# A change to a kernel

A Trainium2 kernel in raw Bass. Each change is traced through the code before it is run; then its result is given, and at the end why.

## The inputs

From the reference program:

~~~python
D_MODEL = 1024
BATCH = 1
SEQ = 512
DEPTH = 1
N_Q_HEADS = 16
N_KV_HEADS = 4
HEAD_DIM = 64
WINDOW = 128
ATTN_BLOCK = 128
ROPE_THETA = 500000.0
ROPE_DIM = HEAD_DIM // 4
HGRN_HEADS = 8
HGRN_DK = 128
HGRN_DV = 128
HGRN_CHUNK = 64
D_FF = 2816
ATTN_WIDTH = N_Q_HEADS * HEAD_DIM
KV_WIDTH = N_KV_HEADS * HEAD_DIM
HGRN_KWIDTH = HGRN_HEADS * HGRN_DK
HGRN_VWIDTH = HGRN_HEADS * HGRN_DV
IN_WIDTHS = (ATTN_WIDTH, KV_WIDTH, KV_WIDTH, HGRN_KWIDTH, HGRN_KWIDTH, HGRN_VWIDTH, HGRN_VWIDTH, D_MODEL, D_MODEL)
D_IN = sum(IN_WIDTHS)
DEEPNORM_ALPHA = (2 * DEPTH) ** 0.25
DEEPNORM_BETA = (8 * DEPTH) ** -0.25
LN_EPS = 1e-5
RMS_EPS = 1e-6
NEG_INF = -1e30
_first_inputs = first_inputs
_narrow_inputs = first_inputs
MIX_WIDTH = D_MODEL // 2
N_BRANCH = 4
EPS = 1e-6
RWKV_HEAD_DIM = 64
RWKV_HEADS = MIX_WIDTH // RWKV_HEAD_DIM
RWKV_DECAY_LORA = 64
RWKV_A_LORA = 64
RWKV_G_LORA = 128
RWKV_DECAY_SCALE = 0.6065306597
RWKV_GN_EPS = 64e-5
GLA_HEADS = 4
GLA_DV = MIX_WIDTH
def setup_inputs(seed=0):
    out = dict(first_inputs(seed))
    for name, value in second_inputs(seed + 1).items():
        if name != "x":
            out[name + "_2"] = value
    for name, value in third_inputs(seed + 2).items():
        if name != "x":
            out[name + "_3"] = value
    return out
def setup_inputs(seed=0):
    import zlib
    import numpy as np
    out = dict(_drawn_inputs(seed))
    spreads = {}
    factors = {'mlstm_i_bias_2': 200.0,
     'gm_ln_g_3': 25.336,
     'gm_ln_b_3': 27.659,
     'gm_b_s_3': 25.994,
     'fox_b_f_3': 46.544,
     'final_norm_g_3': 21.509,
     'ffn_norm_g_3': 3.215,
     'ffn_conv_b_3': 3.1,
     'fox_w_qkvf_3': 8.0,
     'fox_w_o_3': 8.0}
    for name, (base, spread) in spreads.items():
        noise = np.random.default_rng([zlib.crc32(name.encode()), seed]).standard_normal(out[name].shape)
        drawn = base * np.exp(spread * noise) if base else spread * noise
        out[name] = __import__('jax').numpy.asarray(drawn.astype(out[name].dtype))
    for name, factor in factors.items():
        out[name] = (out[name] * factor).astype(out[name].dtype)
    return out
~~~

## The kernel

This version passes the check below. Parts that the changes do not touch are left out, as marked.

~~~python
from contextlib import ExitStack
import math
import numpy as np
import concourse.bass as bass
from concourse import mybir
F32 = mybir.dt.float32
F32R = mybir.dt.float32r
ACT = mybir.ActivationFunctionType
ALU = mybir.AluOpType
AX_X = mybir.AxisListType.X
P = 128
S = 512
TT = S // P
D = 1024
DT = D // P
# ... lines 16 to 38 left out
    for base in (0, 64):
# ... lines 40 to 45 left out
        block = (s // (2 * half)) == (t // (2 * half))
# ... lines 47 to 53 left out
    for base in (0, 8, 64, 72):
# ... lines 55 to 81 left out
LINE = 128
def room(nc, stack, name, shape, dtype):
    t = stack.enter_context(nc.sbuf_tensor(name, shape, dtype))
    fill = -((4 * math.prod(shape[1:]) + 31) // 32 * 32) % LINE // 4
    if fill:
        stack.enter_context(nc.sbuf_tensor(f"{name}_fill", [P, fill], dtype))
    return t
class Stage:
# ... lines 90 to 98 left out
    def sb(self, name, shape, dtype=F32):
        return room(self.nc, self.stack, f"{self.name}_{name}", shape, dtype)
    def ps(self, name, shape):
        return self.stack.enter_context(self.nc.psum_tensor(f"{self.name}_{name}", shape, F32))
    def sem(self, name):
        self.sems.append(self.stack.enter_context(self.nc.semaphore(f"{self.name}_{name}")))
        return self.sems[-1]
class InOrder:
    def __init__(self, eng, sem):
        self.eng, self.sem, self.base, self.n = eng, sem, 0, 0
# ... lines 109 to 117 left out
        self.sem, self.names = sem, names.split()
        assert len(set(self.names)) == len(self.names)
    def wait(self, eng, name, r=0):
# ... lines 121 to 130 left out
        self.sem, self.even = sem, names.split()
# ... lines 132 to 135 left out
    def wait(self, eng, name, r=0):
# ... lines 137 to 145 left out
def tile_cols(k):
    return slice(k * P, (k + 1) * P)
class Ctx:
    def __init__(self, nc, table, column, ring):
        self.nc, self.table, self.column, self.ring = nc, table, column, ring
    def tab(self, name, part=P):
        at, width = TABLE_AT[name]
        return self.table[0:part, at:at + width]
    def col(self, name, i=0, n=1):
        at = COLUMN_AT[name] + i
# ... lines 156 to 158 left out
        self.hi, self.lo = of or (make(f"{name}_hi", shape, F32R), make(f"{name}_lo", shape, F32R))
        self.value = self.hi.bitcast(F32) if hasattr(self.hi, "bitcast") else self.hi[:].bitcast(F32)
# ... lines 161 to 163 left out
    def comes(self, sem, base, step=1):
# ... lines 165 to 171 left out
class Ring:
    RAW, SLOTS = 2, 3
    LOADED, READY = 4, 2
    def __init__(self, nc, stack):
        self.nc = nc
        self.raw = stack.enter_context(nc.sbuf_tensor("w_raw", [P, self.RAW, D], F32))
        self.hi = stack.enter_context(nc.sbuf_tensor("w_hi", [P, self.SLOTS, D], F32R))
        self.lo = stack.enter_context(nc.sbuf_tensor("w_lo", [P, self.SLOTS, D], F32R))
        self.hi_value = self.hi[:, :, :].bitcast(F32)
        self.landed = [stack.enter_context(nc.semaphore(f"w_landed{j}")) for j in range(self.RAW)]
        self.rounded, self.parted, self.used = (stack.enter_context(nc.semaphore(f"w_{n}")) for n in ("rounded", "parted", "used"))
        self.sources, self.taken, self.base, self.end = [], 0, 0, 0
    def add(self, source):
        s = self.taken
        if s < len(self.sources):
            assert repr(self.sources[s]) == repr(source), (s, self.sources[s], source)
        else:
            self.sources.append(source)
        self.taken += 1
        return s
    def follow(self, sources):
        assert self.taken == len(self.sources)
        self.base, self.end = self.end, self.taken
        self.sources.extend(sources)
        self.first_load, self.last_load = self.base + (self.LOADED if self.base else 0), self.end + len(sources)
        self.first_part, self.last_part = self.base + (self.READY if self.base else 0), self.end + (self.READY if sources else 0)
    def clear(self):
        for sem in (*self.landed, self.rounded, self.parted, self.used):
            self.nc.gpsimd.sem_clear(sem)
    def load(self, sp, s):
        if s < self.first_load or s >= self.last_load:
            return
        source = self.sources[s]
        if s >= self.RAW:
            sp.wait_ge(self.parted, s - self.RAW + 1)
        sp.dma_start(self.raw[:, s % self.RAW, 0:source.shape[-1]], source).then_inc(self.landed[s % self.RAW], 16)
# ... lines 208 to 220 left out
    def round(self, act, s):
        if self.mine(s):
            raw, hi, _, _ = self.views(s)
            self.wait_room(act, s)
            act.activation(hi, raw, ACT.Copy).then_inc(self.rounded, 1)
    def rest(self, eng, s):
        if self.mine(s):
            raw, _, lo, value = self.views(s)
# ... lines 229 to 239 left out
    def parts(self, pool):
        for s in range(self.first_part, self.last_part):
            raw, hi, _, _ = self.views(s)
            self.wait_room(pool, s)
            pool.tensor_copy(hi, raw).then_inc(self.rounded, 1)
            self.rest(pool, s)
    def products(self, pe, s, out, x, kt, ks, k0=0, start=True, stop=True, fresh=False):
        slot = s % self.SLOTS
# ... lines 248 to 257 left out
class Ahead:
    def __init__(self, st, c, x, w_d, n, inbox, banks, bias=None):
        self.c, self.x, self.n, self.ring = c, x, n, c.ring
        self.inbox, self.banks, self.bias = inbox, banks, bias or {}
        self.per = len(inbox)
        self.moved = st.sem("moved")
        self.pieces = {}
    def add(self, r, m, source):
        self.pieces[r, m] = self.ring.add(source)
# ... lines 267 to 284 left out
    def move(self, act, r, m):
        act.wait_ge(self.ring.used, self.pieces[r, m] + 1)
        bank = self.banks[m % len(self.banks)]
        if m in self.bias:
            act.activation(self.inbox[m], bank, ACT.Identity, bias=self.bias[m](r)).then_inc(self.moved, 1)
        else:
# ... lines 291 to 306 stand in the diff
        ident_r, masks_r = st.sb("ident_r", [P, P], F32R), st.sb("masks_r", [P, 2, P], F32R)
        top, nmax, rsum, esink, rinv = (st.sb(n, [P, units]) for n in ("top", "nmax", "rsum", "esink", "rinv"))
        sc, tr, o, pj = st.ps("sc", [P, 3, S]), st.ps("tr", [P, 2, S]), st.ps("o", [P, S]), st.ps("pj", [P, 2, S])
# ... lines 310 to 318 stand in the diff
        c.ring.follow(following)
        fetch = {3: 0, 6: 1, 7: 2} if group == 1 else {3: 0, 7: 1, 11: 2, 15: 3}
        halves = [slice(64 * h, 64 * h + 64) for h in range(2)]
        def unit(u):
            return u // 8, u % 8 // 2, u % 2
        with nc.Block() as block:
            @block.sync
            def _(sp):
                c.ring.load_from(sp, c.ring.base)
            @block.tensor
            def _(pe):
                pe.wait_ge(masked, 3)
                def body(p, first, last_round):
                    if rope:
                        ahead.landed(pe, p, group)
                        if not first:
# ... lines 335 to 346 stand in the diff
                    for t in range(TT):
                        last = pe.transpose(tr[:, 1, tile_cols(t)], box[:, group + 1, tile_cols(t)], c.tab("ident"))
                    last.then_inc(vturned, 1)
                    if not last_round:
                        for share in range(2):
# ... lines 352 to 359 stand in the diff
                            pe.wait_ge(exped, units * p + u - 2)
                        elif not first:
                            pe.wait_ge(exped, units * p)
                        k0, n = spans[i][0] * P, len(spans[i]) * P
                        pe.matmul(sc[:, u % 3, 0:n], qz[:, 2 * g + h, tile_cols(i)], kk[:, h % keys, k0:k0 + n], start=True, stop=False)
                        if rope and i:
                            pe.matmul(sc[:, u % 3, 0:P], ident_r[:, :], masks_r[:, 1, :], start=False, stop=False)
                        pe.matmul(sc[:, u % 3, n - P:n], ident_r[:, :], masks_r[:, 0, :], start=False,
                                  stop=True).then_inc(scored, 1)
                    for u in range(3):
                        scores(u)
                    pe.wait_ge(v_ready, 2 * (p + 1))
                    for u in range(units):
# ... lines 373 to 379 left out
                            last = pe.transpose(tr[:, u % 2, tile_cols(b)], prob[:, u % 2, tile_cols(b)], c.tab("ident"))
# ... lines 381 to 383 left out
                        if h:
                            pe.wait_ge(copied, units * p + u + 1)
                            if i == 0 and not (first and g == 0):
                                pe.wait_ge(stored, group * p + g)
                            n = len(spans[i])
                            for b2 in range(2):
                                for b in range(n):
                                    last = pe.matmul(o[:, tile_cols(i)], vz[:, b2, spans[i][b], :],
                                                     probT[:, (u - 1 + b2) % 4, tile_cols(b)],
                                                     start=b2 == 0 and b == 0, stop=b2 == 1 and b == n - 1)
                            last.then_inc(weighed, 1)
                each_round(pairs, body)
            @block.gpsimd
            def _(pool):
# ... lines 398 to 404 stand in the diff
                    if not first:
                        act.wait_ge(scored, units * p)
                        act.wait_ge(weighed, units // 2 * p)
                    if not rope:
                        ahead.landed(act, p)
                        for m in range(2 * group):
# ... lines 411 to 421 stand in the diff
                                       ACT.Copy).then_inc(v_ready, 1)
                    if sinks is not None:
                        q(act.activation(sink[:, :], sinks(2 * group * p, 2 * group), ACT.Copy))
                    def exps(u):
                        g, i, h = unit(u)
                        n = len(spans[i]) * P
                        act.wait_ge(maxed, units * p + u + 1)
                        if sinks is not None:
                            q(act.activation(esink[:, u:u + 1], sink[:, 2 * g + h:2 * g + h + 1], ACT.Exp, bias=nmax[:, u:u + 1]))
                        if not first or u >= 2:
                            act.wait_ge(transposed, units * p + u - 1)
                        act.activation(prob[:, u % 2, 0:n], sc[:, u % 3, 0:n], ACT.Exp, scale=scale,
                                       bias=nmax[:, u:u + 1], accum_out=rsum[:, u:u + 1]).then_inc(exped, 1)
                    def copies(u):
                        n = len(spans[unit(u)[1]]) * P
                        act.wait_ge(transposed, units * p + u + 1)
                        if not first or u >= 4:
                            act.wait_ge(weighed, units // 2 * p + u // 2 - 1)
                        act.activation(probT[:, u % 4, 0:n], tr[:, u % 2, 0:n], ACT.Copy).then_inc(copied, 1)
                    def store(g):
                        act.wait_ge(weighed, units // 2 * p + 4 * (g + 1))
                        if not first or g:
                            act.wait_ge(parted, group * p + g)
                        act.activation(out[:, :], o[:, :], ACT.Copy).then_inc(stored, 1)
# ... lines 446 to 461 left out
            def _(dve):
                dve.memset(qz[:, :, :], 0.0).then_inc(zeroed, 1)
                dve.memset(vz[:, :, :, :], 0.0).then_inc(zeroed, 1)
                dve.memset(kk[:, :, :], 0.0).then_inc(zeroed, 1)
                dve.tensor_copy(ident_r[:, :], c.tab("ident")).then_inc(masked, 1)
# ... lines 467 to 489 stand in the diff
                            dve.wait_ge(scored, units * p)
                        for m in range(group + 1):
                            dve.wait_ge(turned, (group + 1) * p + m + 1)
                            q(dve.tensor_tensor(rq[:, :], sc[:, 2 - m, :], c.tab("sin"), ALU.mult))
                            q(dve.tensor_tensor(box[:, m, :], box[:, m, :], c.tab("cos"), ALU.mult))
                            if m < group:
                                for half, n in zip(halves, (2 * m, 2 * m + 1)):
                                    last = dve.tensor_tensor(qz[half, n, :], box[half, m, :], rq[half, :], ALU.add)
                                    last.then_inc(q_ready, 1)
                                dve.wait_ge(q_ready, 2 * group * p + 2 * m + 2)
                            else:
                                dve.tensor_tensor(kk[:, 0, :], box[:, m, :], rq[:, :], ALU.add).then_inc(k_ready, 1)
                    def maxima(u):
# ... lines 503 to 508 left out
                        else:
                            q(dve.tensor_scalar(top[:, u:u + 1], top[:, u:u + 1], scale,
                                                sinks(2 * group * p + 2 * g + h), ALU.mult, ALU.max))
                            dve.tensor_scalar(nmax[:, u:u + 1], top[:, u:u + 1], -1.0, None, ALU.mult).then_inc(maxed, 1)
                    def normalise(u):
                        n = len(spans[unit(u)[1]]) * P
                        dve.wait_ge(exped, units * p + u + 1)
                        if sinks is not None:
                            q(dve.tensor_tensor(rsum[:, u:u + 1], rsum[:, u:u + 1], esink[:, u:u + 1], ALU.add))
                        q(dve.reciprocal(rinv[:, u:u + 1], rsum[:, u:u + 1]))
                        dve.tensor_scalar(prob[:, u % 2, 0:n], prob[:, u % 2, 0:n], rinv[:, u:u + 1], None,
                                          ALU.mult).then_inc(normed, 1)
# ... lines 521 to 528 stand in the diff
                            store(group * p + u // 8 - 1)
                        normalise(u)
                        if u + 2 < units:
                            maxima(u + 2)
# ... lines 533 to 538 stand in the diff
    q(act.activation(u, v, ACT.Abs))
    q(act.activation(u, u, ACT.Exp, scale=-1.0))
    return act.activation(u, u, ACT.Ln, bias=1.0)
def causal_conv(dve, q, out, pad, taps, weight, bias, done=None):
    q(dve.tensor_scalar(out, pad[:, 0:S], weight(0), bias, ALU.mult, ALU.add))
    for i in range(1, taps):
        last = dve.scalar_tensor_tensor(out, pad[:, i:i + S], weight(i), out, ALU.mult, ALU.add)
# ... lines 546 to 555 left out
    def wait(self, eng, name, r, i=None):
        i = self.per[name] - 1 if i is None else i
        eng.wait_ge(self.sems[name], r * self.per[name] + i + 1)
def rwkv(c, name, x, w_d, up_d, y, lora, keep, kept, spare, gate_d, part_out, pad, following):
    nc = c.nc
    with Stage(nc, name) as st:
# ... lines 562 to 572 left out
        landed, achain, chain, pre, stowed, zeroed = (st.sem(n) for n in ("landed", "achain", "chain", "pre", "stowed", "zeroed"))
# ... lines 574 to 580 left out
        ring, gate_left = c.ring, st.sem("gate_left")
        ahead = Ahead(st, c, x, w_d, 4, [pad[:, n, 1:] for n in range(3)], [b[7][:, :]])
        beside = {}
# ... lines 584 to 600 left out
            def _(sp):
                sp.dma_start(up[:, :, :, :], up_d.rearrange("r p n f -> p r n f")).then_inc(landed, 16)
                sp.dma_start(kept, keep).then_inc(stowed, 16)
                ring.load_from(sp, ring.base)
                sp.wait_ge(stowed, 16)
# ... lines 606 to 636 left out
                            last = pe.transpose(b[out][:, tile_cols(t)], src[:, tile_cols(t)], c.tab("ident"))
# ... lines 638 to 642 left out
                            last = pe.transpose(b[3 * h][:, tile_cols(t)], inv[:, h, t, :], c.tab("ident"))
# ... lines 644 to 852 left out
                        ev.done(dve.tensor_tensor(inv[:, h, :, :], wide("ident"), level[:, h, :, :], ALU.subtract), "inv0")
# ... lines 854 to 916 left out
                    ev.done(dve.tensor_tensor(y.lo[:, p, :], kn[:, :], y.value[:, p, :], ALU.subtract), "stored")
# ... lines 918 to 920 left out
    def __init__(self, c, st, on_pool=False):
        self.c, self.st, self.ring, self.on_pool = c, st, c.ring, on_pool
        self.acc, self.stat = st.ps("acc", [P, self.BANKS, S]), st.ps("stat", [P, 2, S])
        self.done = st.sem("done")
        self.achain, self.dchain = st.sem("achain"), st.sem("dchain")
# ... lines 926 to 941 left out
        self.first, self.n = flow.tiles, len(tiles)
        flow.tiles += len(tiles)
        self.pieces, self.banks, self.freed, self.ends = [], [], [], []
        for t, pieces in enumerate(tiles):
# ... lines 946 to 954 left out
    def sem(self, name):
        return self.flow.st.sem(f"{self.name}_{name}")
    def acc(self, t, bank=0):
        return self.flow.acc[:, self.banks[t][bank], :]
    def tensor(self, pe, after=None):
# ... lines 960 to 996 left out
    def __init__(self, flow, name, w_d, x, hidden, n, gate, together=1):
# ... lines 998 to 1011 left out
    def __init__(self, flow, name, w_d, x, hidden, n, rs, pad, gate, conv, gate_w, gate_b, val_w=None, val_b=None):
        super().__init__(flow, name, [[Piece(part, x, w_d[t, :, part, :], DT) for part in range(2)] for t in range(n)])
        self.hidden, self.rs, self.pad, self.gate, self.conv = hidden, rs, pad, gate, conv
# ... lines 1015 to 1076 left out
    def __init__(self, flow, name, w_d, src, kt, x, alpha, total, squares, sq, landed=None):
# ... lines 1078 to 1100 left out
    def __init__(self, flow, name, before, x, rs, small, g, b, pair=None, squares=None, sq=None):
        self.flow, self.name, self.before, self.x, self.pair, self.rs, self.small = flow, name, before, x, pair, rs, small
        self.g, self.b, self.squares, self.sq = g, b, squares, sq
        self.first = flow.tiles
# ... lines 1105 to 1107 left out
        self.stated, self.msq, self.varied, self.rooted, self.centred, self.scaled, self.normed, self.hid, self.squared, self.summed = (
            flow.st.sem(f"{name}_{n}") for n in
            ("stated", "msq", "varied", "rooted", "centred", "scaled", "normed", "hid", "squared", "summed"))
# ... lines 1111 to 1165 left out
    def __init__(self, flow, name, w_d, src, kt, x, squares, sq, g=None, pair=None, gf=None, squares_f=None, landed=None):
# ... lines 1167 to 1212 left out
    def __init__(self, flow, name, before, squares, rs, count, width=D):
        self.flow, self.before, self.squares, self.rs, self.count, self.width = flow, before, squares, rs, count, width
# ... lines 1215 to 1230 left out
        self.flow, self.before, self.r1, self.rs = flow, before, r1, rs
# ... lines 1232 to 1245 left out
        f, r1, rs = self.flow, self.r1, self.rs
# ... lines 1247 to 1257 left out
        self.flow, self.x, self.n, self.rs, self.g, self.pair, self.tmp = flow, x, n, rs, g, pair, tmp
        self.first = flow.tiles
# ... lines 1260 to 1279 left out
    def __init__(self, flow, name, w_d, x, n, out, rs=None, tmp=None, func=None, together=1):
        super().__init__(flow, name, [row_pieces(0, x, w_d[t], DT) for t in range(n)], together)
        self.rs, self.out, self.tmp, self.func, self.made = rs, out, tmp, func, self.sem("made")
# ... lines 1283 to 1310 left out
        self.hid, self.parted = flow.st.sem(f"{name}_hid"), flow.st.sem(f"{name}_parted")
# ... lines 1312 to 1318 left out
class Values:
    CHUNKS, PIECES = 4, 4
    def __init__(self, flow, name, w_d, x, rs, column, v, rows):
        self.flow, self.x, self.rs, self.column, self.v, self.rows = flow, x, rs, column, v, rows
        self.first, self.s0, self.banks, self.freed = flow.tiles, flow.ring.taken, [], []
# ... lines 1324 to 1333 left out
        self.made, self.gelued, self.turned, self.placed = (
            flow.st.sem(f"{name}_{n}") for n in ("made", "gelued", "turned", "placed"))
# ... lines 1336 to 1341 left out
            last = pe.transpose(f.stat[:, 1, tile_cols(t)], self.rs[:, tile_cols(t)], f.c.tab("ident"))
        last.then_inc(self.turned, 1)
    def place(self, dve):
        dve.wait_ge(self.turned, 1)
        first = self.flow.stat[:, 1, :].rearrange("p (t f) -> p t f", t=TT)[:, :, 0:1]
        dve.tensor_copy(self.column[:, :, :], first).then_inc(self.placed, 1)
    def tensor(self, pe, after=None):
        f, ring = self.flow, self.flow.ring
# ... lines 1350 to 1393 left out
        self.flow, self.v, self.rows, self.u, self.ws, self.bs = flow, v, rows, u, ws, bs
# ... lines 1395 to 1411 left out
    def load(self, sp, bs_d, ws_d, free):
        sp.wait_ge(self.flow.done, free)
        for h in range(2):
            sp.dma_start(self.bs[h], bs_d[:, 4 * h:4 * h + 4, :]).then_inc(self.landed, 16)
            sp.dma_start(self.ws[h], ws_d[:, 4 * h:4 * h + 4, :]).then_inc(self.landed, 16)
# ... lines 1417 to 1622 left out
    def sem(self, name):
        return self.side.st.sem(f"{self.name}_{name}")
# ... lines 1625 to 1702 left out
class Chunked(Branch):
# ... lines 1704 to 1720 left out
    TOGETHER = 1
    def rows(self, h):
        return slice(0, P) if self.TOGETHER == 1 else slice(64 * (h % 2), 64 * (h % 2) + 64)
# ... lines 1724 to 1859 left out
class Gla(Chunked):
    LOG, RATE, TOGETHER = ACT.Copy, 1.0 / 16, 2
# ... lines 1862 to 2059 left out
    def place(self, i):
        return (3 * (i % 2), 1, 2)
    def scores(self, b, j):
        at = S - P if j == 3 else 0
        return b[(1, 2, 3, 2)[j]][:, at:at + S - j * P]
# ... lines 2065 to 2131 left out
    def picks(self, dve, i):
        for h in range(2):
            pick_row(dve, self.c, self.pick[:, h, :], 2 * i + 8 + h).then_inc(self.picked, 1)
# ... lines 2135 to 2187 left out
        def place(name, make):
            with ExitStack() as s:
                return make(lambda n, shape: room(nc, s, f"{name}_{n}", shape, F32))
# ... lines 2191 to 2236 left out
            def _(sp):
                gla.sync(sp, a["gla_fup"])
                c.ring.load_from(sp, c.ring.base)
            @block.tensor
            def _(pe):
                lanes.tensor_move(pe, b)
                side.tensor(pe, first * DT)
                lanes.tensor_turn(pe, b)
                lanes.tensor_ends(pe, b)
                gla.tensor(pe, b)
                ml.tensor(pe, b)
                sd.tensor(pe, b)
            @block.gpsimd
            def _(pool):
                c.ring.parts(pool)
            @block.scalar
            def _(act):
                q = InOrder(act, achain)
                side.scalar(act, 1)
                lanes.scalar(act, q, b)
                side.scalar(act, first - 1)
                gla.scalar(act, q, b)
                ml.scalar(act, q, b, gla)
                sd.scalar(act, q, b, ml)
# ... lines 2261 to 2304 left out
            def _(sp):
                c.ring.load_from(sp, c.ring.base)
            @block.tensor
            def _(pe):
                side.tensor(pe, first * DT)
                hg.tensor(pe, b)
            @block.gpsimd
            def _(pool):
                c.ring.parts(pool)
            @block.scalar
            def _(act):
                q = InOrder(act, achain)
                hg.scalar_first(act)
                side.scalar(act, first)
                hg.scalar(act, q, b)
            @block.vector
            def _(dve):
                q = InOrder(dve, dchain)
                hg.vector_first(dve, q)
                hg.zero(dve)
                side.vector(dve, q, first)
                hg.vector(dve, q, b)
# ... lines 2327 to 2342 left out
            def _(sp):
                ring.load(sp, 0)
                ring.load(sp, 1)
                for n in range(4):
                    sp.dma_start(x[:, 2 * n:2 * n + 2, :], a["x"][:, 2 * n:2 * n + 2, :]).then_inc(x_landed[n], 16)
                for s in (2, 3):
                    ring.load(sp, s)
                sp.dma_start(c.table[:, :], a["table"]).then_inc(landed, 16)
                sp.dma_start(c.column[:, :], a["column"]).then_inc(landed, 16)
                ring.load_from(sp, 4)
            @block.tensor
            def _(pe):
                up.tensor(pe)
                down.tensor(pe)
                pe.wait_ge(landed, 32)
                ln.tensor(pe)
                first.tensor(pe)
# ... lines 2360 to 2406 left out
            def _(sp):
                c.ring.load_from(sp, c.ring.base)
            @block.tensor
            def _(pe):
                mg.tensor(pe)
                wo.tensor(pe)
                ln2.tensor(pe)
                up.tensor(pe)
                down.tensor(pe)
                ln3.tensor(pe)
                root.tensor(pe)
                narrow.tensor(pe)
                first.tensor(pe)
# ... lines 2420 to 2495 left out
            def _(sp):
                for k in range(DT):
                    sp.dma_start(x[:, k, :], kept[:, k, :]).then_inc(x_back[k], 16)
                    ring.load(sp, ring.base + k)
                for s in range(ring.base + DT, gmv.s0):
                    ring.load(sp, s)
                gms.load(sp, a["gm_bs"], a["gm_ws"], down.first)
                ring.load_from(sp, gmv.s0)
# ... lines 2504 to 2545 left out
            def _(pool):
                ring.rests(pool)
# ... lines 2548 to 2578 left out
def last_ffn(c, a, x, xn, y, hidden, w, rs, out_d):
    nc = c.nc
    with Stage(nc, "s4") as st:
        f = Flow(c, st)
        finished, stored = st.sem("finished"), st.sem("stored")
# ... lines 2584 to 2593 left out
            def _(sp):
                c.ring.load_from(sp, c.ring.base)
                for k in range(DT):
                    sp.wait_ge(finished, k + 1)
                    sp.dma_start(out_d[:, k, :], x[:, k, :]).then_inc(stored, 16)
                sp.wait_ge(stored, 16 * DT)
            @block.tensor
            def _(pe):
                wo.tensor(pe)
                up.tensor(pe, {0: root.tensor})
                down.tensor(pe)
                root_f.tensor(pe)
            @block.scalar
            def _(act):
                q = InOrder(act, f.achain)
                c.ring.round_first(act)
                wo.scalar(act)
                root.scalar(act, q)
                up.scalar(act)
                down.scalar(act)
                root_f.scalar(act, q)
# ... lines 2615 to 2627 left out
def build(nc, a, out_d):
    with ExitStack() as keep:
        def sb(name, shape, stack=keep):
            return room(nc, stack, name, shape, F32)
        def pair(name, tiles_, stack):
            return Pair(lambda n, shape, dtype: stack.enter_context(nc.sbuf_tensor(n, shape, dtype)), name, [P, tiles_, S])
        keep.enter_context(nc.sbuf_tensor("first_fill", [P, 8], F32))
# ... lines 2635 to 2640 left out
        with ExitStack() as blocks:
            xn, rs = pair("xn", DT, blocks), sb("rs", [P, S], blocks)
            with ExitStack() as s:
                sb("y_held", [P, 2 * DT * S], s)
                box_a = sb("box_a", [P, 4, S], s)
# ... lines 2646 to 2652 left out
            with ExitStack() as s:
# ... lines 2654 to 2658 left out
                attention(c, "att", xn, a["att_w"], y_a, [[0], [0, 1], [1, 2], [2, 3]], 2,
                          qb=lambda p: c.col("att_qb", p), kb=lambda r: c.col("att_kb", r), vb=lambda r: c.col("att_vb", r),
                          sinks=lambda h, n=1: c.col("sinks", h, n), rope=True, box=box_a,
                          following=[a["hg_w"][0, :, m, :] for m in range(4)])
# ... lines 2663 to 2670 left out
            with ExitStack() as s:
                half = lambda n: s.enter_context(nc.sbuf_tensor(n, [P, FT, S], F32R))
# ... lines 2673 to 2705 left out
                hidden0 = pair("hidden40", 2 * DT, s)
            with ExitStack() as s:
                sb("held3", [P, 2 * FT * S], s)
                w = Scratch(lambda n, shape: sb(f"{n}3", shape, s))
                mixer_end(c, a, x, xn, y_0, y_s, part, gates, merged, hidden, w, m, mixed, hidden0, rs, kept, box_a,
# ... lines 2711 to 2718 stand in the diff
                last_ffn(c, a, x, xn, y, hidden, w, rs, out_d)
        ring.clear()
def lay_out(i):
    i = {k: np.asarray(v) for k, v in i.items()}
# ... lines 2723 to 2760 left out
    r2, k2, v2, wlo, alo, glo, gq, gk, gv, gf, go, mqk, mv, mi, mf, mo, sz, sx, sb_, sc, sdt, fg = np.split(w, np.cumsum(
# ... lines 2762 to 2850 left out
~~~

## The check

Each version is built for the chip and then run in the instruction-level simulator with its race detector on. The run must end, and the outputs must be finite and agree with the reference within bounds. A version can fail by a data race, a semaphore race, a deadlock, NaN or inf, wrong values, a read of memory that it has not written, or a refusal by the build. The simulator fills memory that was never written with NaN and refuses most reads of bytes that still belong to an earlier tile. The race detector takes semaphore waits and drains, with what follows from them, as order. Queue order serves between TensorE's matmuls and transposes, except in the row-tile case below; on another engine it does not order a compute instruction's write after an earlier compute instruction's read, whatever the distance. It also counts as data races, when nothing orders them, two engines on one PSUM bank and 32-partition quadrant, reads included; two matmuls from different row tiles of one tiling mode into one bank and quadrant; and two Pool instructions in which different Q7 cores both read or both write the same 16 partitions, the cores being counted from each operand's start partition. A wait on an engine's compute instruction covers its earlier compute instructions. Most reads of SBUF or PSUM bytes last written under another tensor's name are refused, padding included.

## Change 1, to the kernel above

~~~diff
--- before.py
+++ after.py
@@ -291,16 +291,16 @@
             act.activation(self.inbox[m], bank, ACT.Copy).then_inc(self.moved, 1)
     def landed(self, eng, r, m=None):
         self.wait_moved(eng, r * self.per if m is None else (r - 1) * self.per + m + 1)
-def attention(c, name, x, w_d, y, spans, group, qb=None, kb=None, vb=None, sinks=None, forget=None, rope=False, box=None, following=()):
+def attention(c, name, x, w_d, y, spans, group, qb=None, kb=None, vb=None, sinks=None, rope=False, box=None, following=()):
     nc = c.nc
     scale = 0.125
     pairs, units = DT // group, 8 * group
-    keys = 1 if forget is None else 2
+    keys = 1
     with Stage(nc, name) as st:
         st.sb("box_held", [P, group + 2, S])
         qz, vz = st.sb("qz", [P, 2 * group, S]), st.sb("vz", [P, 2, TT, P])
         kk = st.sb("kk", [P, keys, S])
-        rq, pick = st.sb("rq", [P, S]), st.sb("pick", [P, 2, P])
+        rq = st.sb("rq", [P, S])
         out = st.sb("out", [P, S])
         prob, probT = st.sb("prob", [P, 2, S]), st.sb("probT", [P, 4, S])
         sink = st.sb("sink", [P, 2 * group])
@@ -310,9 +310,9 @@
         masked = st.sem("masked")
         vturned, zeroed, parted, outed, turned, q_ready, k_ready, v_ready = (
             st.sem(n) for n in ("vturned", "zeroed", "parted", "outed", "turned", "q_ready", "k_ready", "v_ready"))
-        scored, maxed, exped, normed, transposed, copied, weighed, stored, chain, achain, rows_made, rows_here, picked = (
+        scored, maxed, exped, normed, transposed, copied, weighed, stored, chain, achain = (
             st.sem(n) for n in ("scored", "maxed", "exped", "normed", "transposed", "copied", "weighed", "stored",
-                                "chain", "achain", "rows_made", "rows_here", "picked"))
+                                "chain", "achain"))
         bias = {m: (lambda r, m=m: qb(r * group + m)) for m in range(group)} | {group: kb, group + 1: vb} if qb else {}
         ahead = Ahead(st, c, x, w_d, pairs, [box[:, m, :] for m in range(group + 2)], [pj[:, m, :] for m in range(2)], bias)
         ahead.add_all(w_d)
@@ -335,12 +335,6 @@
                             pe.wait_ge(exped, units * p)
                         for m in range(group + 1):
                             pe.matmul(sc[:, 2 - m, :], c.tab("rot"), box[:, m, :], start=True, stop=True).then_inc(turned, 1)
-                    if forget is not None:
-                        pe.wait_ge(picked, 2 * (p + 1))
-                        if not first:
-                            pe.wait_ge(exped, units * p)
-                        for h in range(2):
-                            pe.matmul(sc[:, 1 + h, :], pick[:, h, :], forget[:, :], start=True, stop=True).then_inc(rows_made, 1)
                     ahead.landed(pe, p)
                     if not first:
                         pe.wait_ge(copied, units * p)
@@ -352,8 +346,6 @@
                             ahead.tensor_share(pe, p + 1, share, units)
                     pe.wait_ge(q_ready, 2 * group * (p + 1))
                     pe.wait_ge(k_ready, keys * (p + 1))
-                    if forget is not None:
-                        pe.wait_ge(rows_here, 2 * (p + 1))
                     def scores(u):
                         g, i, h = unit(u)
                         if u >= 3:
@@ -398,7 +390,7 @@
                 c.ring.parts(pool)
             @block.scalar
             def _(act):
-                act.wait_ge(zeroed, 3 if forget is None else 5)
+                act.wait_ge(zeroed, 3)
                 act.preload_act_table_set("exp_and_others")
                 q = InOrder(act, achain)
                 def body(p, first, last_round):
@@ -411,11 +403,6 @@
                             act.activation(qz[halves[m % 2], m, :], box[halves[m % 2], m // 2, :], ACT.Copy).then_inc(q_ready, 1)
                         for h in range(keys):
                             act.activation(kk[halves[h], h, :], box[halves[h], group, :], ACT.Copy).then_inc(k_ready, 1)
-                    if forget is not None:
-                        for h in range(2):
-                            row = slice(64 - 64 * h, 65 - 64 * h)
-                            act.wait_ge(rows_made, 2 * p + h + 1)
-                            act.activation(kk[row, h, :], sc[row, 1 + h, :], ACT.Copy).then_inc(rows_here, 1)
                     act.wait_ge(vturned, p + 1)
                     for h in range(2):
                         act.activation(vz[:, h, :, halves[h]], tr[:, 1, :].rearrange("p (t f) -> p t f", t=TT)[:, :, halves[h]],
@@ -467,23 +454,12 @@
                 for n, mask in enumerate(("mask_diag", "mask_prev")):
                     dve.tensor_copy(masks_r[:, n, :], c.tab(mask)).then_inc(masked, 1)
                 dve.wait_ge(zeroed, 3)
-                if forget is not None:
-                    for h in range(2):
-                        dve.memset(qz[64 - 64 * h:65 - 64 * h, h, :], 1.0).then_inc(zeroed, 1)
-                    dve.wait_ge(zeroed, 5)
                 q = InOrder(dve, chain)
                 def store(pair):
                     dve.wait_ge(stored, pair + 1)
                     dve.tensor_copy(y.hi[:, pair, :], out[:, :]).then_inc(outed, 1)
                     dve.wait_ge(outed, pair + 1)
                     dve.tensor_tensor(y.lo[:, pair, :], out[:, :], y.value[:, pair, :], ALU.subtract).then_inc(parted, 1)
-                def picks(p, first=False):
-                    if not first:
-                        dve.wait_ge(rows_made, 2 * p)
-                    for h in range(2):
-                        pick_row(dve, c, pick[:, h, :], 2 * p + h).then_inc(picked, 1)
-                if forget is not None:
-                    picks(0, True)
                 def body(p, first, last_round):
                     if rope:
                         if not first:
@@ -521,8 +497,6 @@
                     maxima(0)
                     maxima(1)
                     for u in range(units):
-                        if u == 4 and forget is not None and not last_round:
-                            picks(p + 1)
                         if u == 1 and not first:
                             store(group * p - 1)
                         if u % 8 == 2 and u > 8:
@@ -533,6 +507,243 @@
                     if last_round:
                         store(group * p + group - 1)
                 each_round(pairs, body)
+def forgetting(c, name, x, w_d, y, forget, box, following):
+    nc = c.nc
+    scale, pairs, units = 0.125, DT, 8
+    with Stage(nc, name) as st:
+        st.sb("box_held", [P, 3, S])
+        qz, kk, vz = st.sb("qz", [P, 2, 2, S]), st.sb("kk", [P, 2, 2, S]), st.sb("vz", [P, 2, 2, TT, P])
+        out, prob, probT = st.sb("out", [P, S]), st.sb("prob", [P, 2, S]), st.sb("probT", [P, 4, S])
+        ident_r, mask_r = st.sb("ident_r", [P, P], F32R), st.sb("mask_r", [P, P], F32R)
+        top, nmax, rsum, rinv = (st.sb(n, [P, pairs * units]) for n in ("top", "nmax", "rsum", "rinv"))
+        sc, tr, o, pj = st.ps("sc", [P, 3, S]), st.ps("tr", [P, 2, S]), st.ps("o", [P, S]), st.ps("pj", [P, 2, S])
+        cleared, one, rows_here, masked, q_ready, k_ready, v_moved, vturned, v_ready = (
+            st.sem(n) for n in ("cleared", "one", "rows_here", "masked", "q_ready", "k_ready", "v_moved", "vturned", "v_ready"))
+        scored, topped, maxed, exped, inverted, normed, transposed, copied, weighed, stored, outed, parted = (
+            st.sem(n) for n in ("scored", "topped", "maxed", "exped", "inverted", "normed", "transposed", "copied", "weighed",
+                                "stored", "outed", "parted"))
+        pieces = {(p, m): c.ring.add(w_d[p, :, m, :]) for p in range(1, pairs) for m in range(3)}
+        c.ring.follow(following)
+        last = pairs * units
+        halves = [slice(64 * h, 64 * h + 64) for h in range(2)]
+        ones = [slice(64 - 64 * h, 65 - 64 * h) for h in range(2)]
+        def blocks(U):
+            return U % units // 2 + 1
+        def pieces_of(p):
+            return [(p, m, k) for m in range(3) for k in range(DT)]
+        def beside(p, u):
+            if p + 1 == pairs:
+                return []
+            return pieces_of(p + 1)[4 * u:4 * u + 4] if u < 4 else pieces_of(p + 1)[8 + 2 * u:10 + 2 * u]
+        def slot(p, n):
+            return (9 * p + n) % 2
+        def wait_slot(eng, p, n):
+            if n == 1:
+                p_, n_ = p - 1, units
+            elif n == 0:
+                p_, n_ = p - 1, units - 1
+            else:
+                p_, n_ = p, n - 2
+            if p_ >= 0:
+                if n_ == 0:
+                    eng.wait_ge(v_ready, 2 * (p_ + 1))
+                else:
+                    eng.wait_ge(copied, units * p_ + n_)
+        with nc.Block() as block:
+            @block.sync
+            def _(sp):
+                def rows(p):
+                    if p < 2:
+                        sp.wait_ge(cleared, 6 * p + 4)
+                    else:
+                        sp.wait_ge(scored, units * (p - 1))
+                    for h in range(2):
+                        sp.dma_start(kk[ones[h], p % 2, h, :], forget[2 * p + h:2 * p + h + 1, :]).then_inc(rows_here, 16)
+                rows(0)
+                for s in range(c.ring.base, c.ring.last_load):
+                    at = s - c.ring.base
+                    if at % 3 == 0 and 3 <= at < 3 * pairs:
+                        rows(at // 3)
+                    c.ring.load(sp, s)
+            @block.tensor
+            def _(pe):
+                def fill(p, u):
+                    for q, m, k in beside(p, u):
+                        if k == 0:
+                            if m == 0:
+                                pe.wait_ge(k_ready, 2 * q)
+                            elif m == 1 and q > 1:
+                                pe.wait_ge(v_moved, q - 1)
+                            elif m == 2:
+                                pe.wait_ge(q_ready, 2 * q + 2)
+                        c.ring.products(pe, pieces[q, m], pj[:, (3 * q + m) % 2, :], x, DT, [k])
+                def turn_values(p):
+                    if p:
+                        pe.wait_ge(v_moved, p)
+                    wait_slot(pe, p, 0)
+                    for t in range(TT):
+                        done = pe.transpose(tr[:, slot(p, 0), tile_cols(t)], box[:, 2, tile_cols(t)], c.tab("ident"))
+                    done.then_inc(vturned, 1)
+                def scores(U):
+                    p, h = U // units, U % 2
+                    n, i = blocks(U) * P, blocks(U) - 1
+                    if U % units == 0:
+                        pe.wait_ge(rows_here, 32 * (p + 1))
+                        pe.wait_ge(q_ready, 2 * (p + 1))
+                        pe.wait_ge(k_ready, 2 * (p + 1))
+                    if U >= 3:
+                        pe.wait_ge(exped, U - 2)
+                    pe.matmul(sc[:, U % 3, 0:n], qz[:, p % 2, h, tile_cols(i)], kk[:, p % 2, h, 0:n], start=True, stop=False)
+                    pe.matmul(sc[:, U % 3, n - P:n], ident_r[:, :], mask_r[:, :], start=False, stop=True).then_inc(scored, 1)
+                def weigh(U):
+                    p, i = U // units, blocks(U) - 1
+                    pe.wait_ge(copied, U + 1)
+                    pe.wait_ge(v_ready, 2 * (p + 1))
+                    if i == 0 and p:
+                        pe.wait_ge(stored, p)
+                    for h in range(2):
+                        for b in range(i + 1):
+                            done = pe.matmul(o[:, tile_cols(i)], vz[:, p % 2, h, b, :], probT[:, (U - 1 + h) % 4, tile_cols(b)],
+                                             start=h == 0 and b == 0, stop=h == 1 and b == i)
+                    done.then_inc(weighed, 1)
+                fill(0, 0)
+                turn_values(0)
+                pe.wait_ge(masked, 2)
+                for U in range(3):
+                    scores(U)
+                for U in range(last):
+                    p, u = U // units, U % units
+                    if U:
+                        fill(p, u)
+                    if U and u == 0:
+                        turn_values(p)
+                    pe.wait_ge(normed, U + 1)
+                    wait_slot(pe, p, u + 1)
+                    for b in range(blocks(U)):
+                        done = pe.transpose(tr[:, slot(p, u + 1), tile_cols(b)], prob[:, U % 2, tile_cols(b)], c.tab("ident"))
+                    done.then_inc(transposed, 1)
+                    if U + 3 < last:
+                        scores(U + 3)
+                    if U and U % 2 == 0:
+                        weigh(U - 1)
+                weigh(last - 1)
+            @block.gpsimd
+            def _(pool):
+                for q in range(2):
+                    for h in range(2):
+                        pool.memset(kk[halves[1 - h], q, h, :], 0.0).then_inc(cleared, 1)
+                        pool.memset(qz[halves[1 - h], q, h, :], 0.0).then_inc(cleared, 1)
+                    pool.wait_ge(cleared, 6 * q + 4)
+                    for h in range(2):
+                        pool.memset(vz[:, q, h, :, halves[1 - h]], 0.0).then_inc(cleared, 1)
+                    pool.wait_ge(cleared, 6 * q + 6)
+                c.ring.parts(pool)
+            @block.scalar
+            def _(act):
+                act.preload_act_table_set("exp_and_others")
+                def queries(p):
+                    act.wait_ge(c.ring.used, pieces[p, 0] + 1)
+                    if p >= 2:
+                        act.wait_ge(scored, units * (p - 1))
+                    for h in range(2):
+                        act.activation(qz[halves[h], p % 2, h, :], pj[halves[h], 3 * p % 2, :], ACT.Copy).then_inc(q_ready, 1)
+                def keys(p):
+                    act.wait_ge(c.ring.used, pieces[p, 1] + 1)
+                    if p >= 2:
+                        act.wait_ge(scored, units * (p - 1))
+                    for h in range(2):
+                        act.activation(kk[halves[h], p % 2, h, :], pj[halves[h], (3 * p + 1) % 2, :], ACT.Copy).then_inc(k_ready, 1)
+                def values(p):
+                    act.wait_ge(c.ring.used, pieces[p, 2] + 1)
+                    act.wait_ge(vturned, p)
+                    act.activation(box[:, 2, :], pj[:, (3 * p + 2) % 2, :], ACT.Copy).then_inc(v_moved, 1)
+                def place(p):
+                    act.wait_ge(vturned, p + 1)
+                    if p >= 2:
+                        act.wait_ge(weighed, units // 2 * (p - 1))
+                    turned = tr[:, slot(p, 0), :].rearrange("p (t f) -> p t f", t=TT)
+                    for h in range(2):
+                        act.activation(vz[:, p % 2, h, :, halves[h]], turned[:, :, halves[h]], ACT.Copy).then_inc(v_ready, 1)
+                def exps(U):
+                    n = blocks(U) * P
+                    act.wait_ge(maxed, U + 1)
+                    if U >= 2:
+                        act.wait_ge(transposed, U - 1)
+                    act.activation(prob[:, U % 2, 0:n], sc[:, U % 3, 0:n], ACT.Exp, scale=scale, bias=nmax[:, U:U + 1],
+                                   accum_out=rsum[:, U:U + 1]).then_inc(exped, 1)
+                def norms(U):
+                    n = blocks(U) * P
+                    act.wait_ge(inverted, U + 1)
+                    act.activation(prob[:, U % 2, 0:n], prob[:, U % 2, 0:n], ACT.Copy, scale=rinv[:, U:U + 1]).then_inc(normed, 1)
+                def copies(U):
+                    n = blocks(U) * P
+                    act.wait_ge(transposed, U + 1)
+                    if U >= 4:
+                        act.wait_ge(weighed, U // 2 - 1)
+                    act.activation(probT[:, U % 4, 0:n], tr[:, slot(U // units, U % units + 1), 0:n], ACT.Copy).then_inc(copied, 1)
+                def store(p):
+                    act.wait_ge(weighed, units // 2 * (p + 1))
+                    if p:
+                        act.wait_ge(parted, p)
+                    act.activation(out[:, :], o[:, :], ACT.Copy).then_inc(stored, 1)
+                for h in range(2):
+                    act.activation(qz[halves[h], 0, h, :], box[halves[h], 0, :], ACT.Copy).then_inc(q_ready, 1)
+                place(0)
+                exps(0)
+                exps(1)
+                norms(0)
+                for U in range(last):
+                    p, u = U // units, U % units
+                    if U and u == 0:
+                        place(p)
+                    if u == 1 and p:
+                        store(p - 1)
+                    copies(U)
+                    if U + 1 < last:
+                        norms(U + 1)
+                    if U + 2 < last:
+                        exps(U + 2)
+                    if p + 1 < pairs:
+                        if u == 1:
+                            queries(p + 1)
+                        if u == 3:
+                            keys(p + 1)
+                        if u == 7:
+                            values(p + 1)
+                store(pairs - 1)
+            @block.vector
+            def _(dve):
+                for h in range(2):
+                    dve.tensor_copy(kk[halves[h], 0, h, :], box[halves[h], 1, :]).then_inc(k_ready, 1)
+                dve.tensor_copy(ident_r[:, :], c.tab("ident")).then_inc(masked, 1)
+                dve.tensor_copy(mask_r[:, :], c.tab("mask_diag")).then_inc(masked, 1)
+                for q in range(2):
+                    dve.wait_ge(cleared, 6 * q + 4)
+                    for h in range(2):
+                        dve.memset(qz[ones[h], q, h, :], 1.0).then_inc(one, 1)
+                def split(p):
+                    dve.wait_ge(stored, p + 1)
+                    dve.tensor_copy(y.hi[:, p, :], out[:, :]).then_inc(outed, 1)
+                    dve.wait_ge(outed, p + 1)
+                    dve.tensor_tensor(y.lo[:, p, :], out[:, :], y.value[:, p, :], ALU.subtract).then_inc(parted, 1)
+                def maxima(U):
+                    n = blocks(U) * P
+                    dve.wait_ge(scored, U + 1)
+                    dve.tensor_reduce(top[:, U:U + 1], sc[:, U % 3, 0:n], AX_X, ALU.max).then_inc(topped, 1)
+                    dve.wait_ge(topped, U + 1)
+                    dve.tensor_scalar(nmax[:, U:U + 1], top[:, U:U + 1], -scale, None, ALU.mult).then_inc(maxed, 1)
+                def invert(U):
+                    dve.wait_ge(exped, U + 1)
+                    dve.reciprocal(rinv[:, U:U + 1], rsum[:, U:U + 1]).then_inc(inverted, 1)
+                maxima(0)
+                maxima(1)
+                for U in range(last):
+                    if U % units == 2 and U > units:
+                        split(U // units - 1)
+                    invert(U)
+                    if U + 2 < last:
+                        maxima(U + 2)
+                split(pairs - 1)
 def pick_row(dve, c, out, row):
     return dve.tensor_scalar(out, c.tab("ones"), c.table[:, bass.ds(row + TABLE_AT["ident"][0], 1)], None, ALU.mult)
 def log_sigmoid_act(act, q, u, v):
@@ -2711,8 +2922,7 @@
                           [a["fox_w"][1, :, m, :] for m in range(3)] + [a["fox_w"][2, :, 0, :]])
             with ExitStack() as s:
                 y = pair("y_fox", DT, s)
-                attention(c, "fox", xn, a["fox_w"], y, [list(range(i + 1)) for i in range(TT)], 1, forget=rs, box=box_a,
-                          following=[a["fox_o"][t] for t in range(4)])
+                forgetting(c, "fox", xn, a["fox_w"], y, rs, box_a, [a["fox_o"][t] for t in range(4)])
             with ExitStack() as s:
                 hidden = pair("hidden41", 2 * DT, s)
                 w = Scratch(lambda n, shape: sb(f"{n}4", shape, s))
~~~

### Trace

1. Hunks in order.
 - `attention` loses `forget`, `pick`, three semaphores and every `if forget` block; `keys = 1`; the wait on `zeroed` becomes 3.
 - `forgetting` is new. SBUF: `qz`, `kk`, `vz` doubled by pair parity, `out`, `prob`, `probT`, `ident_r`, `mask_r`, and four statistics of [P, 64]. PSUM: `sc` 3 banks, `tr` 2, `o` 1, `pj` 2, which is 8. It adds 21 semaphores and row DMAs from `forget`.
 - The call passes `rs` as `forget`, `box_a` as box, and four following pieces.

2. `attention`'s removals. With forget None, `keys` was 1, `zeroed` 3, and the removed blocks were skipped. The "att" call passes no `forget`, so its engine sections issue the same instructions as before. Closed.

3. Inbox. The call before keeps `fox_w[1, :, m]` for m 0..2 and `fox_w[2, :, 0]` as its following list, so four ring pieces are already loaded, and two are already parted (READY 2). `pieces` adds p 1..7, m 0..2: 21 pieces, the first four matched by the `repr` assertion in `Ring.add`. The row DMA test `at % 3 == 0 and 3 <= at < 24` meets at = 3..21, giving rows(1)..rows(7). `c.ring.load` skips s below `first_load`, but the loop starts at base, so rows(1) at at=3 still goes out. Each of p 1..7 gets its rows once.

4. Can `rows(p)` on the sync queue deadlock with loads? rows(2) at at=6 waits `scored >= 8`, and rows(p) waits `scored >= 8(p-1)`. Loads at >= 6 stand behind it. Scores of pair 0 need pair 0 data only. While U runs through 0..7, fill(0,u) wants pieces of pair 1 (at 0..2), and all are loaded. scores(7) is issued at U=4, so rows(2) goes at U=4. For rows(3), at=9 waits scored 16: scores(15) is issued at U=12, and needs `rows_here >= 64`, from rows(1), already issued. fill(1,·) needs at 3..5, loaded. Generally fill(p) needs at 3p..3p+2; those loads stand behind rows(p), which waits scored 8(p-1), met in pair p-2. No cycle.

5. `rows_here` with two rows DMAs in flight: the wait `>= 32*(p+1)` counts both DMAs of every pair so far. Could rows(p+1) increments fill in for rows(p)? rows(1) issues once at=3 is reached, with `cleared >= 10`; rows(0) may still be in flight, in principle. `rows_here >= 32` is pe's wait for pair 0, while rows(1) may add up to 32 more increments to the same semaphore. Nothing on the sync queue waits for `rows_here` between them. The DMA page of the Trainium skill warns of this: two DMAs in flight sharing one semaphore let a wait pass before the earlier one has landed.

6. What sits between rows(0) and rows(1)? On sync: rows(0); for at 0..2, `ring.load` returns at once since s < `first_load` = base + 4; then rows(1) waits `cleared >= 10`. That needs Pool to finish pair 1's four memsets, which says nothing of rows(0)'s landing. So the increments of rows(0) and rows(1) can be mixed, and pe's `wait_ge(rows_here, 32)` can be met by 16 of one and 16 of another. Two row DMAs for h=0 and h=1 share the semaphore too, but a total of 32 covers both. The mix across pairs is the issue.

7. Do later pairs close? rows(2) waits `scored >= 8`, and scored needs pe past `rows_here >= 32` only. rows(1) may therefore be in flight while rows(2) issues, and the wait `rows_here >= 64` could be met by rows(0) plus part of rows(1) and rows(2). Nothing orders rows(1)'s landing before rows(2)'s issue. In general rows(p+1) waits `scored >= 8p`, which follows pe's wait 32*p, covering rows(0..p-1), not rows(p). So these `scored` waits leave rows(p) and rows(p+1) unordered against each other.

8. Do both rows write disjoint bytes? Pair parity splits p and p+1, so no write overlap. The fault is a wait at 32(p+1) that different increments can meet. A detector that credits a wait only with increments that must have come finds kk's row read by `scores` unordered with the DMA write; one that looks at the semaphore calls it a semaphore race.

9. Was `forget` ready? `rs` is an SBUF tensor of the previous block, ended by the block. Rows 2p..2p+1 lie within 16 heads. Closed.

10. kk ordering. Pool clears `kk[halves[1-h], q, h]`, and the row lands in `ones[h]`: partition 64 for h=0, 0 for h=1, both inside that half. `cleared >= 6q+4` covers the four clears of q, as Pool waits on `6q+4` before the vz clears and on `6q+6` before the next q. For q=1 that is 6+4=10, exact. DVE's ones wait likewise.

11. Does pe wait for `one` (the ones written into qz)? `scores` waits `rows_here`, `q_ready`, `k_ready`, with no wait on `one`. On DVE `one` precedes `maxima(0)`, which waits for scored: pe's first product may run before the memset. DVE issues k_ready, then masked, then waits for `cleared`, then the memset of `qz[ones[h], 0, h]`; pe's first `scores` needs `k_ready >= 2` and `masked >= 2`, both before `one`. `cleared` reaches pe only through `rows_here`. So pe's read of `qz[:, 0, h]` races with DVE's memset. No printed line waits on `one`.

12. The same holds at q=1: `one` for pair 1 is issued before `maxima(0)` on DVE. pe reads pair 1 from scores(8), after normed 6, hence after `inverted`, a DVE instruction later than `one`, so a wait on DVE covers it. For pair 0, scores(0..2) come before any such wait; scores(0) reads `qz[:, 0, 0]` and scores(1) `qz[:, 0, 1]`. The write at partition 64 can be unordered with the matmul.

13. Other places. `wait_slot` and slot: (9p+n)%2 alternates over all uses, and the wait names the use two before; for n=0, pair p-1's n=7. Consistent. `pj` bank (3q+m)%2: q=2,m=0 uses bank 0, last held by (1,1), moved under `k_ready` 2·2=4. Right. For q=1,m=0 the bank 1 `pj` was drained in the prior stage. `place` waits `vturned`, and pair 0 or 1 writes vz in its own half, disjoint from the Pool clears in bytes; but `weigh` reads the cleared half with no direct wait on the vz clears. For q=0 they precede cleared 7, while `rows_here` chains from cleared 4; ring pieces parted by Pool afterwards order pe by `fill`, at u=1 with piece (1,0) or later, mostly.

14. Ranking. The unwaited `one` gives an unordered write and read of `qz` on the first two scores of pair 0, on the plain schedule, with DMA latency the only thing that usually makes it benign. The `rows_here` mixing of steps 5 to 7 is a semaphore whose wait at 32 can be met by rows(1)'s increments; rows(1) issues once Pool has cleared pair 1. Both are on the opening of the first pair. The missing wait is certain on every schedule and needs no in-flight reasoning, so a data race is the forecast, with the semaphore race a close second.

Verdict before the run: it fails with a data race (chance of passing: 5 in 100).

### Result

The version failed with a semaphore race.

~~~text
SemaphoreRace: PE (I-27071) waits for semaphore $227 fox_rows_here >= 32, which can be met by SP (I-26983) (incremented it to 16), SP (I-26984) (incremented it to 32) and also by SP (I-26984) (incremented it to 32), SP (I-26986) (incremented it to 48): on hardware the wait may pass after either.
~~~

## Trying a fix

Steps 5 to 7 found it: on `fox_rows_here`, I-26983 and I-26984 are `rows(0)`, I-26986 the first DMA of `rows(1)`, all in flight together. Each `rows(p)` must follow the landing of `rows(p - 1)`. Step 11's missing wait on `one` is mended too.

~~~diff
--- before.py
+++ after.py
@@ -558,4 +558,6 @@
                     else:
                         sp.wait_ge(scored, units * (p - 1))
+                    if p:
+                        sp.wait_ge(rows_here, 32 * p)
                     for h in range(2):
                         sp.dma_start(kk[ones[h], p % 2, h, :], forget[2 * p + h:2 * p + h + 1, :]).then_inc(rows_here, 16)
@@ -610,4 +612,5 @@
                 turn_values(0)
                 pe.wait_ge(masked, 2)
+                pe.wait_ge(one, 4)
                 for U in range(3):
                     scores(U)
~~~

The sync wait puts every increment of `rows(p)` after the 32·p that the tensor engine counted, so no mix remains. It waits only on DMAs already issued, so no cycle arises. `one` reaches 4 after Pool's first ten clears, none of which needs the tensor engine; it also orders pair 0's `vz` clears through `cleared >= 10`. No semaphore or space is added. A fault hidden later in `forgetting` is the remaining risk. Chance of passing: 83 in 100.

The patched version passed the check.

The run confirms that no mixed count is left; it was not made on a chip. The patch cures the fault, giving up the overlap of successive row DMAs. "Each `rows(p)` must follow the landing" is too strong: increments ordered after the tensor engine's wait would be safe too. `one >= 4` adds order; 2 would serve pair 0. No run tested that hunk alone, so no run shows whether the check needs it.

## Why change 1 failed

For a wait like this one, for at least a count of equal DMA increments, an uncounted increment is safe only when ordered after the wait or after the increments that the wait counted. The message shows the breach: the wait for 32 can be met with an increment of `rows(1)`. The Trainium skill's DMA page asks for one semaphore per in-flight slot. Before the change ScalarE wrote the rows, and pair p+1's copies waited `rows_made`, from matmuls behind the tensor engine's wait for pair p.

A chip can be harmed too: that page reports stale reads on trn2 from such sharing. For pair 0, `kk` could then still hold cleared zeros in that row.

The trace in hindsight. Steps 5 to 7 traced the reported fault correctly; step 14 ranked it wrongly. That the missing wait on `one` is "certain on every schedule" is true of the code, but it does not decide which fault is reported. In `scores`, `pe.wait_ge(rows_here, 32 * (p + 1))` stands before the matmul that reads `qz`, so the tensor engine meets the ambiguous wait first; that this decided the report is inferred. Step 8 had already allowed for a detector that looks at the semaphore.

Step 14 also counts "the first two scores", but `scores(0)` to `scores(2)` all precede any wait that covers `one`, as step 12 lists.

Step 13 lets `fill` cover the vz clears through ring pieces from u=1. Pieces 0 and 1 were parted in the previous stage (`READY` is 2). Piece 2 is first used at U=4, after `weigh(1)` at U=2, so `fill` does not order that product after those clears. DVE does: it waits `cleared >= 10` before `maxima(0)`, and `weigh(1)` follows `invert(1)` through `normed` and `copied`.

The patched version waits for `one` before the first scores, which closes the gap of step 11. No data race was reported in the failing run.

To carry over. When increments for successive buffers share one semaphore, check that each increment that a wait does not count is ordered after that wait or after the increments that it counts. If not, a wait for at least a count of equal DMA increments can be met by a mixture of both, even where the buffers are disjoint.
